# A change to a kernel

A Trainium2 kernel in Tile. Each change is traced through the code before it is run; then its result is given, and at the end why.

## The inputs

From the reference program:

~~~python
D_MODEL = 1024
BATCH = 1
SEQ = 256
DEPTH = 2
MEM_LEN = 256
N_MIXERS = 4
GROUP_WIDTH = D_MODEL // 4
MIX_WIDTH = N_MIXERS * GROUP_WIDTH
HEAD_DIM = 64
N_HEADS_GROUP = GROUP_WIDTH // HEAD_DIM
NORM_EPS = 1e-6
CONV_WIDTH = 4
LRU_BLOCKS = N_HEADS_GROUP
LRU_C = 8.0
SB_QBLOCK = 128
SSM_HEADS = N_HEADS_GROUP
SSM_HEAD_DIM = HEAD_DIM
SSM_INNER = SSM_HEADS * SSM_HEAD_DIM
SSM_NGROUPS = 2
SSM_STATE = 128
SSM_CHUNK = 128
SSM_CONV_CH = SSM_INNER + 2 * SSM_NGROUPS * SSM_STATE
MOBA_BLOCK = 256
MOBA_TOPK = 3
MOBA_QCHUNK = 32
ROPE_THETA = 10000.0
XATTN_HEADS = 4
XATTN_HEAD_DIM = D_MODEL // XATTN_HEADS
MOE_GROUPS = 4
MOE_EXPERTS_PER_GROUP = 4
MOE_EXPERTS = MOE_GROUPS * MOE_EXPERTS_PER_GROUP
MOE_TOPK = 2
MOE_FF = D_MODEL // 4
IN_SPLITS = (GROUP_WIDTH, GROUP_WIDTH, 3 * GROUP_WIDTH, SSM_INNER, SSM_CONV_CH, SSM_HEADS, 3 * GROUP_WIDTH)
IN_WIDTH = sum(IN_SPLITS)
kernel_name = 'hybrid_hymba_rglru_sb_ssd_moba_hmoe'
~~~

The reference program's inputs, by name, type and shape:

~~~text
x: float32 [1, 256, 1024]
mem: float32 [1, 256, 1024]
mix_norm_g: float32 [2, 1024]
w_in: float32 [2, 1024, 3076]
lru_conv_w: float32 [2, 4, 256]
lru_conv_b: float32 [2, 256]
lru_wr: float32 [2, 4, 64, 64]
lru_br: float32 [2, 256]
lru_wi: float32 [2, 4, 64, 64]
lru_bi: float32 [2, 256]
lru_lambda: float32 [2, 256]
ssm_conv_w: float32 [2, 4, 768]
ssm_conv_b: float32 [2, 768]
ssm_dt_bias: float32 [2, 4]
ssm_a_log: float32 [2, 4]
ssm_d: float32 [2, 4]
group_norm_g: float32 [2, 1024]
w_out: float32 [2, 1024, 1024]
xattn_norm_g: float32 [2, 1024]
mem_norm_g: float32 [2, 1024]
xattn_wq: float32 [2, 1024, 1024]
xattn_wkv: float32 [2, 1024, 2048]
xattn_wo: float32 [2, 1024, 1024]
ffn_norm_g: float32 [2, 1024]
router_group_w: float32 [2, 1024, 4]
router_group_b: float32 [2, 4]
router_expert_w: float32 [2, 1024, 16]
router_expert_b: float32 [2, 16]
expert_w1: float32 [2, 16, 1024, 256]
expert_w3: float32 [2, 16, 1024, 256]
expert_w2: float32 [2, 16, 256, 1024]
final_norm_g: float32 [1024]
~~~

## The kernel

This version passes the check below. Parts that the changes do not touch are left out, as marked.

~~~python
import math
from contextlib import ExitStack
import numpy as np
import concourse.bass as bass
from concourse import mybir
F32 = mybir.dt.float32
F32R = mybir.dt.float32r
I32 = mybir.dt.int32
AF = mybir.ActivationFunctionType
ALU = mybir.AluOpType
AX = mybir.AxisListType
ET = mybir.EngineType
PS = bass.MemoryType.PSUM
P = 128
D = 1024
T = 256
DEPTH = 2
NK = D // P
EPS = 1e-6
NE = 16
CAP = 64
NPAIR = NE // 2
NAMES = (["xs", "B", "C", "z", "lx", "lg", "bq", "bk", "mq", "mk", "mv"] + [f"o{g}" for g in range(4)]
         + [f"k{h}" for h in range(4)] + [f"v{h}" for h in range(4)] + [f"q{h}" for h in range(4)] + [f"wo{h}" for h in range(4)]
         + [f"e{e}{c}" for e in range(NE) for c in "abc"])
CHUNK = {n: i for i, n in enumerate(NAMES)}
NCHUNK = len(NAMES)
NV = 260
HL = 3
PRM = {}
_o = 0
for _n, _w in (("g_mix", 8), ("g_x", 8), ("g_mem", 8), ("g_ffn", 8), ("g_grp", 8), ("lcw", 8), ("lcb", 2), ("lbr", 2),
               ("lbi", 2), ("lam", 2), ("scw", 24), ("scb", 6), ("dsk", 2), ("dtb", 4), ("alog", 4), ("rb", 20),
               ("wr", 256), ("wi", 256), ("wrt", 160)):
    PRM[_n] = (_o, _o + _w)
    _o += _w
NPRM = _o
CST = {}
_o = 0
for _n, _w in (("ident", 128), ("gt", 128), ("ge", 128), ("lt", 128), ("le", 128), ("ones", 128), ("rot", 128), ("cos", 256),
               ("sin", 256), ("neg", 128), ("iota", 64), ("rank", 4)):
    CST[_n] = (_o, _o + _w)
    _o += _w
NCST = _o
def constants():
    c = np.zeros((P, NCST), np.float32)
    def put(n, v):
        c[:, CST[n][0]:CST[n][1]] = v
    p, f = np.arange(P)[:, None], np.arange(P)[None, :]
    put("ident", p == f)
    put("gt", p > f)
    put("ge", p >= f)
    put("lt", p < f)
    put("le", p <= f)
    put("ones", 1.0)
    rot = np.zeros((P, P), np.float32)
    for b in range(0, P, 64):
        for i in range(32):
            rot[b + 32 + i, b + i] = -1.0
            rot[b + i, b + 32 + i] = 1.0
    put("rot", rot)
    half = 32
    inv = np.power(np.float32(10000.0), -np.arange(half, dtype=np.float32) / np.float32(half)).astype(np.float32)
    ang = (np.arange(T, dtype=np.float32)[:, None] * inv[None, :]).astype(np.float32)
    put("cos", np.tile(np.cos(ang).T, (4, 1)))
    put("sin", np.tile(np.sin(ang).T, (4, 1)))
    put("neg", np.where(f > p, np.float32(-1e30), np.float32(0)))
    put("iota", np.broadcast_to(np.arange(1, 65, dtype=np.float32), (P, 64)))
    put("rank", np.broadcast_to(np.arange(4, 0, -1, dtype=np.float32), (P, 4)))
    return c
def body(tc, nc, a, dbg=None):
    V, A, G, TE = nc.vector, nc.scalar, nc.gpsimd, nc.tensor
    dbg = dbg or (lambda *x: None)
    def fb(ap):
        return ap.bitcast(F32)
    with ExitStack() as es:
        def pool(name, **kw):
            return es.enter_context(tc.tile_pool(name=name, **kw))
        cp = pool("const", bufs=1)
        sp = pool("state", bufs=1)
# ... lines 81 to 83 left out
        tp = pool("opT", bufs=1)
        kp = pool("scr", bufs=1)
        sm = pool("small", bufs=2)
        pp = pool("psum", bufs=8, space=PS)
        def ps():
            return pp.tile([P, 512], F32, name="ps", tag="ps")
        cst = cp.tile([P, NCST], F32, name="cst")
        nc.scalar.dma_start(cst, a["cst"])
        def C(n):
            return cst[:, CST[n][0]:CST[n][1]]
        ident = C("ident")
        half2 = cp.tile([P, 2], F32, name="half2")
        G.memset(half2, -0.5)
        tiny = cp.tile([P, 1], F32, name="tiny")
        G.memset(tiny, 1e-36)
        cnt = cp.tile([P, DEPTH, NE], F32, name="cnt")
        def run(rounds, dq):
            x = sp.tile([P, 2, D], F32, name="x")
            dq.dma_start(x, a["x"].rearrange("(b p) d -> p b d", p=P))
            last = []
            def after(ins, to):
                tc.add_manual_dep(ins.ins, to.ins.name, mybir.DependencyInfo(mybir.DependencyClass.NoSync, mybir.DependencyReason.DATA),
                                  reason="pieces in order")
            def big(tag):
                return kp.tile([P, 2048], F32, name=tag, tag=tag)
            def t2():
                return kp.tile([P, 2, T], F32, name="t2", tag="t2", bufs=8)
            def t1(n=256):
                return kp.tile([P, n], F32, name="t1", tag="t1", bufs=4)
            def chunk(l, n, into=None):
                w = wp.tile([P, NK * NV], F32, name="w", tag="w") if into is None else into
                if n == "bv":
                    dq.dma_start(w, a["wv"][l])
                else:
                    w = w[:, 0:2048]
                    dq.dma_start(w, a["ws"][l * NCHUNK + CHUNK[n]])
                return w
            def power(ms):
                r = sm.tile([P, 2], F32, name="rstd")
                G.tensor_tensor(r, ms, half2, op=ALU.pow)
                return r
            def norm(src, xn):
                ss = sm.tile([P, 2], F32, name="ss")
                A.activation(xn[:, 0, :], src[:, 0, :], AF.Square, accum_out=ss[:, 0:1])
                V.scalar_tensor_tensor(xn[:, 1, :], src[:, 1, :], 1.0, src[:, 1, :], op0=ALU.mult, op1=ALU.mult,
                                       accum_out=ss[:, 1:2])
                V.tensor_scalar(ss, ss, 1.0 / D, EPS, op0=ALU.mult, op1=ALU.add)
                r = power(ss)
                A.activation(xn[:, 0, :], src[:, 0, :], AF.Copy, scale=r[:, 0:1])
                V.tensor_scalar(xn[:, 1, :], src[:, 1, :], r[:, 1:2], None, op0=ALU.mult)
                return r
            def rows2(tag):
                return big(tag).rearrange("p (b d) -> p b d", b=2)
            def transposed(xn):
                for kk in range(NK // 2):
                    t = ps().rearrange("p (a t) -> p a t", a=2)
                    for i in range(2):
                        for b in range(2):
                            k = 2 * kk + i
                            TE.transpose(t[:, i, b * P:(b + 1) * P], xn[:, b, k * P:(k + 1) * P], ident)
                    for i in range(2):
                        yield 2 * kk + i, t[:, i, :]
            def split(hi, lo, src, scale=None):
                if scale is None:
                    return A.activation(hi, src, AF.Copy), V.tensor_tensor(lo, src, fb(hi), op=ALU.subtract)
                return (A.activation(hi, src, AF.Copy, scale=scale),
                        V.scalar_tensor_tensor(lo, src, scale, fb(hi), op0=ALU.mult, op1=ALU.subtract))
            def normT(src, g, h, tag):
                xn = rows2(tag)
                norm(src, xn)
                for k, t in transposed(xn):
                    split(h[0][:, k, :], h[1][:, k, :], t, g[:, k:k + 1])
                return h
            def opT():
                return tp.tile([P, NK, T], F32R, name="th"), tp.tile([P, NK, T], F32R, name="tl")
            def parts():
                return yp.tile([P, 2, T], F32R, name="yh"), yp.tile([P, 2, T], F32R, name="yl")
            def wsplit(w):
                n = w.shape[-1]
                wh = hp.tile([P, 2 * NV], F32R, name="wh", tag="wh")[:, 0:n]
                wl = hp.tile([P, 2 * NV], F32R, name="wl", tag="wl")[:, 0:n]
                for ins in split(wh, wl, w):
                    if len(last) >= HL:
                        after(ins, last[-HL])
                return wh, wl
            def proj_fm(w, h):
                o = ps().rearrange("p (a t) -> p a t", a=2)
                for c in range(4):
                    wh, wl = wsplit(w[:, c * 512:(c + 1) * 512])
                    for k in range(2):
                        kk = 2 * c + k
                        for j in range(2):
                            f = slice(k * 256 + j * P, k * 256 + (j + 1) * P)
                            first = kk == 0 and j == 0
                            TE.matmul(o[:, j, :], wh[:, f], h[0][:, kk, :], start=first, stop=False, skip_group_check=True)
                            TE.matmul(o[:, j, :], wh[:, f], h[1][:, kk, :], start=False, stop=False, skip_group_check=True)
                            mm = TE.matmul(o[:, j, :], wl[:, f], h[0][:, kk, :], start=False, stop=kk == NK - 1, skip_group_check=True)
                    last.append(mm)
                return o
            def proj_tm(w, n, h):
                if n > 256:
                    o = [ps()[:, 0:n] for _ in range(2)]
                else:
                    bank = ps()
                    o = [bank[:, 0:n], bank[:, n:2 * n]]
                for c in range(4):
                    wh, wl = wsplit(w[:, 2 * c * n:2 * (c + 1) * n])
                    for k in range(2):
                        kk = 2 * c + k
                        f = slice(k * n, (k + 1) * n)
                        for b in range(2):
                            t = slice(b * P, (b + 1) * P)
                            first = kk == 0 and (b == 0 or n > 256)
                            TE.matmul(o[b], h[0][:, kk, t], wh[:, f], start=first, stop=False, skip_group_check=True)
                            TE.matmul(o[b], h[0][:, kk, t], wl[:, f], start=False, stop=False, skip_group_check=True)
                            mm = TE.matmul(o[b], h[1][:, kk, t], wh[:, f], start=False, stop=kk == NK - 1, skip_group_check=True)
                    last.append(mm)
                return o
            def proj_out(w, y, r=None):
                for n in range(2):
                    o = [ps(), ps()]
                    for k in range(2):
                        p = 2 * n + k
                        wh, wl = wsplit(w[:, p * 512:(p + 1) * 512])
                        for b in range(2):
                            t = slice(b * P, (b + 1) * P)
                            TE.matmul(o[b], y[0][:, k, t], wh, start=k == 0, stop=False)
                            TE.matmul(o[b], y[0][:, k, t], wl, start=False, stop=False)
                            mm = TE.matmul(o[b], y[1][:, k, t], wh, start=False, stop=k == 1)
                        last.append(mm)
                    for b in range(2):
                        s = x[:, b, n * 512:(n + 1) * 512]
                        if r is None:
                            V.tensor_tensor(s, s, o[b], op=ALU.add)
                        else:
                            V.scalar_tensor_tensor(s, o[b], r[:, b:b + 1], s, op0=ALU.mult, op1=ALU.add)
            def log1p(out, e, n, name):
                d = sm.tile([P, n], F32, name=name + "d")
                V.tensor_scalar(d, e, 2.0, None, op0=ALU.add)
                r = sm.tile([P, n], F32, name=name + "r")
                V.reciprocal(r, d)
                s = sm.tile([P, n], F32, name=name + "s")
                V.tensor_tensor(s, e, r, op=ALU.mult)
                q = sm.tile([P, n], F32, name=name + "q")
                V.tensor_tensor(q, s, s, op=ALU.mult)
                h = sm.tile([P, n], F32, name=name + "h")
                V.tensor_scalar(h, q, 1.0 / 17, None, op0=ALU.mult)
                for k in (15, 13, 11, 9, 7, 5, 3):
                    V.scalar_tensor_tensor(h, h, 1.0 / k, q, op0=ALU.add, op1=ALU.mult)
                V.scalar_tensor_tensor(h, h, 1.0, s, op0=ALU.add, op1=ALU.mult)
                V.tensor_scalar(out, h, 2.0, None, op0=ALU.mult)
            prms = {}
            def params(l):
                prm = cp.tile([P, NPRM], F32, name="prm", bufs=2)
                G.dma_start(prm, a["prm"][l])
                prms[l] = prm
            def par(l, n):
                return prms[l][:, PRM[n][0]:PRM[n][1]]
            mems = {}
            def memory(l):
                m = rows2("bv")
                G.dma_start(m, a["mem"].rearrange("(b p) d -> p b d", p=P))
                mT = sp.tile([P, NK, T], F32R, name="mTh"), sp.tile([P, NK, T], F32R, name="mTl")
                mems[l] = dict(mT=normT(m, par(l, "g_mem"), mT, "OT"))
                mems[l]["k"] = sp.tile([P, NK, T], F32, name="kT")
                mems[l]["v"] = sp.tile([P, 2, D], F32, name="vm")
            def memory_key(l, h):
                o = proj_fm(chunk(l, f"k{h}"), mems[l]["mT"])
                A.copy(mems[l]["k"][:, 2 * h:2 * h + 2, :], o)
            def memory_value(l, h):
                o = proj_tm(chunk(l, f"v{h}"), 256, mems[l]["mT"])
                for b in range(2):
                    A.copy(mems[l]["v"][:, b, h * 256:(h + 1) * 256], o[b])
            def rows(h):
                return slice(64 * (h % 2), 64 * (h % 2) + 64)
            def at(h):
                return 2 * (h % 2) + h // 2
            def mixers(l, fill):
                def pr(n):
                    return par(l, n)
                prm = prms[l]
                sw2 = sm.tile([P, 30], F32, name="sw2")
                V.tensor_scalar(sw2, prm[:, PRM["scw"][0]:PRM["scb"][1]], 0.5, None, op0=ALU.mult)
                lb2 = sm.tile([P, 4], F32, name="lb2")
                V.tensor_scalar(lb2, prm[:, PRM["lbr"][0]:PRM["lbi"][1]], 0.5, None, op0=ALU.mult)
                c4 = sm.tile([P, 2], F32, name="c4")
                e2 = sm.tile([P, 2], F32, name="e2")
                A.activation(e2, pr("lam"), AF.Abs)
                A.activation(e2, e2, AF.Exp, scale=-1.0)
                log1p(c4, e2, 2, "lp")
                V.scalar_tensor_tensor(c4, pr("lam"), 0.0, c4, op0=ALU.min, op1=ALU.subtract)
                V.tensor_scalar(c4, c4, 4.0, None, op0=ALU.mult)
                negA = sm.tile([P, 4], F32, name="negA")
                A.activation(negA, pr("alog"), AF.Exp)
                V.tensor_scalar(negA, negA, -1.0, None, op0=ALU.mult)
                h = normT(x, pr("g_mix"), opT(), "xn")
                def conv(dst, o, w, b):
                    V.tensor_scalar(dst, o, w[:, 3:4], b, op0=ALU.mult, op1=ALU.add)
                    for s in (1, 2, 3):
                        V.scalar_tensor_tensor(dst[:, s:], o[:, :T - s], w[:, 3 - s:4 - s], dst[:, s:], op0=ALU.mult, op1=ALU.add)
                def group(gi, yg):
                    sq = t2()
                    A.activation(sq, yg, AF.Square)
                    o = ps()
                    for b in range(2):
                        for j in range(2):
                            TE.matmul(o[:, b:b + 1], sq[:, j, b * P:(b + 1) * P], C("ones")[:, 0:1], start=j == 0, stop=j == 1)
                    ms = sm.tile([P, 2], F32, name="gms")
                    V.tensor_scalar(ms, o[:, 0:2], 1.0 / T, EPS, op0=ALU.mult, op1=ALU.add)
                    r = power(ms)
                    y = parts()
                    for j in range(2):
                        k = 2 * gi + j
                        split(y[0][:, j, :], y[1][:, j, :], yg[:, j, :], pr("g_grp")[:, k:k + 1])
                    return y, r
                if l == 0:
                    fill(2)
                bv = big("bv")
                vb = bv[:, 1024:1536].rearrange("p (b f) -> p b f", b=2)
                vd = bv[:, 1536:2048].rearrange("p (b f) -> p b f", b=2)
                o = proj_tm(chunk(l, "bv"), NV, h)
                v = sm.tile([P, 2, 4], F32, name="dtv")
                for b in range(2):
                    V.tensor_tensor(v[:, b, :], o[b][:, 256:260], pr("dtb"), op=ALU.add)
                    A.copy(vb[:, b, :], o[b][:, 0:256])
                vf = v.rearrange("p b h -> p (b h)")
                e8 = sm.tile([P, 8], F32, name="e8")
                A.activation(e8, vf, AF.Abs)
                A.activation(e8, e8, AF.Exp, scale=-1.0)
                dt = sm.tile([P, 8], F32, name="dt")
                log1p(dt, e8, 8, "dp")
                V.scalar_tensor_tensor(dt, vf, 0.0, dt, op0=ALU.max, op1=ALU.add)
                Ac = sm.tile([P, 2, 4], F32, name="Ac")
                V.tensor_tensor(Ac, dt.rearrange("p (b h) -> p b h", b=2), negA[:, None, :].to_broadcast([P, 2, 4]), op=ALU.mult)
                Acf = Ac.rearrange("p b h -> p (b h)")
                bg = big("S")
                xbc = bg[:, 0:1536].rearrange("p (i t) -> p i t", i=6)
                Xc = bg[:, 1536:2048].rearrange("p (b h d) -> p b h d", b=2, h=4)
                for c, n in enumerate(("xs", "B", "C")):
                    o = proj_fm(chunk(l, n), h)
                    for j in range(2):
                        i = 2 * c + j
                        conv(xbc[:, i, :], o[:, j, :], sw2[:, 4 * i:4 * i + 4], sw2[:, 24 + i:25 + i])
                    sl = slice(2 * c, 2 * c + 2)
                    th = t2()
                    A.activation(th, xbc[:, sl, :], AF.Tanh)
                    V.scalar_tensor_tensor(xbc[:, sl, :], th, 1.0, xbc[:, sl, :], op0=ALU.add, op1=ALU.mult)
                xs, Bf, Cf = xbc[:, 0:2, :], xbc[:, 2:4, :], xbc[:, 4:6, :]
                bg = big("qT")
                LA = bg[:, 0:1024].rearrange("p (i t) -> p i t", i=8)
                L = bg[:, 1024:2048].rearrange("p (b h t) -> p b h t", b=2, h=4)
                V.tensor_tensor(LA, C("gt")[:, None, :].to_broadcast([P, 8, P]), Acf[:, :, None].to_broadcast([P, 8, P]), op=ALU.mult)
                for b in range(2):
                    o = ps().rearrange("p (h t) -> p h t", h=4)
# ... lines 338 to 345 left out
                CB = bg[:, 512:1024].rearrange("p (h t) -> p h t", h=4)
# ... lines 347 to 388 left out
                    V.scalar_tensor_tensor(yc[:, j, :], xs[:, j, :], pr("dsk")[:, j:j + 1], o[:, j, :], op0=ALU.mult, op1=ALU.add)
# ... lines 390 to 399 left out
                for j in range(2):
                    conv(xc[:, j, :], o[:, j, :], pr("lcw")[:, 4 * j:4 * j + 4], pr("lcb")[:, j:j + 1])
                for gi, (wn, dst) in enumerate((("wr", tr), ("wi", ti))):
                    o = ps().rearrange("p (a t) -> p a t", a=2)
                    for j in range(2):
                        TE.matmul(o[:, j, :], pr(wn)[:, j * P:(j + 1) * P], xc[:, j, :], start=True, stop=True)
                    for j in range(2):
                        A.activation(dst[:, j, :], o[:, j, :], AF.Tanh, scale=0.5, bias=lb2[:, 2 * gi + j:2 * gi + j + 1])
                V.scalar_tensor_tensor(xc, ti, 1.0, xc, op0=ALU.add, op1=ALU.mult)
                for j in range(2):
                    V.tensor_scalar(tr[:, j, :], tr[:, j, :], 1.0, c4[:, j:j + 1], op0=ALU.add, op1=ALU.mult)
                og = proj_fm(chunk(l, "lg"), h)
                ge = t2()
                A.activation(ge, og, AF.Square)
                V.tensor_scalar(ge, ge, 0.044715, 1.0, op0=ALU.mult, op1=ALU.add)
                V.tensor_tensor(ge, ge, og, op=ALU.mult)
                A.activation(ge, ge, AF.Tanh, scale=math.sqrt(2.0 / math.pi))
                V.scalar_tensor_tensor(ge, ge, 1.0, og, op0=ALU.add, op1=ALU.mult)
                A.activation(av, tr, AF.Exp)
# ... lines 419 to 436 left out
                SEG = ((0, 0), (1, 1), (0, 1))
# ... lines 438 to 468 left out
                def pv(w, vt):
                    o = ps().rearrange("p (j t) -> p j t", j=2)
                    for hd in range(4):
                        q = rows(hd)
                        f = slice(64 * hd, 64 * hd + 64)
                        TE.matmul(o[q, hd // 2, 0:P], vt[:, 0, f], w[:, 0, at(hd), :], start=True, stop=True)
                        TE.matmul(o[q, hd // 2, P:], vt[:, 0, f], w[:, 2, at(hd), :], start=True, stop=False)
                        TE.matmul(o[q, hd // 2, P:], vt[:, 1, f], w[:, 1, at(hd), :], start=False, stop=True)
                    return o
# ... lines 478 to 513 left out
                nm = sm.tile([P, 8], F32, name="nm")
                V.tensor_reduce(nm[:, 0:4], s0, axis=AX.X, op=ALU.max, negate=True)
                V.tensor_reduce(nm[:, 4:8], s1, axis=AX.X, op=ALU.max, negate=True)
                su = sm.tile([P, 8], F32, name="su")
# ... lines 518 to 535 left out
                dbg(f"yd{l}", yd)
                proj_out(chunk(l, "o1"), *group(1, yb))
                fill(1)
                proj_out(chunk(l, "o3"), *group(3, yd))
                fill(3 if l == 0 else 1)
            def attend(l):
                kT, vm = mems[l]["k"], mems[l]["v"]
                h = normT(x, par(l, "g_x"), opT(), "xn")
                ys = []
                for hd in range(4):
                    qT = t2()
                    A.activation(qT, proj_fm(chunk(l, f"q{hd}"), h), AF.Copy, scale=1.0 / 16)
                    o = ps().rearrange("p (b t) -> p b t", b=2)
                    for b in range(2):
                        for c in range(2):
                            TE.matmul(o[:, b, :], qT[:, c, b * P:(b + 1) * P], kT[:, 2 * hd + c, :], start=c == 0, stop=c == 1)
                    nm = sm.tile([P, 2], F32, name="xnm")
                    V.tensor_reduce(nm, o, axis=AX.X, op=ALU.max, negate=True)
                    su = sm.tile([P, 2], F32, name="xsu")
                    p = t2()
                    for b in range(2):
                        A.activation(p[:, b, :], o[:, b, :], AF.Exp, bias=nm[:, b:b + 1], accum_out=su[:, b:b + 1])
                    V.reciprocal(su, su)
                    for b in range(2):
                        V.tensor_scalar(p[:, b, :], p[:, b, :], su[:, b:b + 1], None, op0=ALU.mult)
                    o = ps().rearrange("p (m t) -> p m t", m=2)
                    for mb in range(2):
                        for b in range(2):
                            TE.transpose(o[:, mb, b * P:(b + 1) * P], p[:, b, mb * P:(mb + 1) * P], ident)
                    pT = t2()
                    V.tensor_copy(pT, o)
                    o = ps().rearrange("p (c t) -> p c t", c=2)
                    for c in range(2):
                        for mb in range(2):
                            f = hd * 256 + c * P
                            TE.matmul(o[:, c, :], vm[:, mb, f:f + P], pT[:, mb, :], start=mb == 0, stop=mb == 1)
                    y = parts()
                    split(y[0], y[1], o)
                    ys.append(y)
                    if hd:
                        proj_out(chunk(l, f"wo{hd - 1}"), ys[hd - 1])
                proj_out(chunk(l, "wo3"), ys[3])
            def route(l):
# ... lines 579 to 592 left out
                lg = sm.tile([P, 2, 20], F32, name="lg")
                for b in range(2):
                    V.scalar_tensor_tensor(lg[:, b, :], o[:, b * 20:(b + 1) * 20], r[:, b:b + 1], par(l, "rb"), op0=ALU.mult, op1=ALU.add)
                dbg(f"lg{l}", lg)
                n4 = [0]
                def bc(t):
                    return t[:, :, :, None].to_broadcast([P, 2, t.shape[2], 4])
                def argmax(src, ng):
                    n4[0] += 1
                    nm = f"am{n4[0]}"
                    mx = sm.tile([P, 2, ng], F32, name=nm + "mx")
                    V.tensor_reduce(mx, src, axis=AX.X, op=ALU.max)
                    eq = sm.tile([P, 2, ng, 4], F32, name=nm + "eq")
                    V.tensor_tensor(eq, src, bc(mx), op=ALU.is_equal)
                    V.tensor_tensor(eq, eq, C("rank")[:, None, None, :].to_broadcast([P, 2, ng, 4]), op=ALU.mult)
                    km = sm.tile([P, 2, ng], F32, name=nm + "km")
                    V.tensor_reduce(km, eq, axis=AX.X, op=ALU.max)
                    V.tensor_tensor(eq, eq, bc(km), op=ALU.is_equal)
                    return eq, mx
# ... lines 612 to 614 left out
                le2 = sm.tile([P, 2, 4, 4], F32, name="le2")
# ... lines 616 to 619 left out
                asg = sm.tile([P, 2, NE], F32, name="asg")
# ... lines 621 to 627 left out
                pos = sm.tile([P, 2, NE], F32, name="pos")
                V.scalar_tensor_tensor(pos, o[:, :2 * NE].rearrange("p (b e) -> p b e", b=2), 1.0, asg, op0=ALU.add, op1=ALU.mult)
                nh = tp.tile([P, 2, D], F32R, name="nh", tag="th")
                nl = tp.tile([P, 2, D], F32R, name="nl", tag="tl")
                for b in range(2):
                    split(nh[:, b, :], nl[:, b, :], xn[:, b, :])
                dg = sm.tile([P, 2, 4], F32, name="dg")
                V.tensor_tensor(dg, lg[:, :, 0:4], mg.to_broadcast([P, 2, 4]), op=ALU.subtract)
                A.activation(dg, dg, AF.Exp)
                pg = sm.tile([P, 2, 1], F32, name="pg")
# ... lines 638 to 640 left out
                w1 = sm.tile([P, 2, 4], F32, name="w1")
# ... lines 642 to 650 left out
                cm = sm.tile([P, 2, NE, 2], F32R, name="cm")
# ... lines 652 to 659 left out
            def experts(l, rnd, extras, nh, nl, pos, cm):
                gf = par(l, "g_ffn")
                if rnd:
                    sh = sm.tile([P, 2, NE], F32, name="sh")
                    V.tensor_scalar(sh, pos, float(-CAP * rnd), None, op0=ALU.add)
                else:
                    sh = pos
                S, XT = [], []
                for qr in range(4):
                    s = yp.tile([P, 2, 4, CAP], F32R, name="S", tag=("yh", "yl")[qr % 2])
                    V.tensor_tensor(s, C("iota")[:, None, None, :].to_broadcast([P, 2, 4, CAP]),
                                    sh[:, :, 4 * qr:4 * qr + 4, None].to_broadcast([P, 2, 4, CAP]), op=ALU.is_equal)
                    s = s.rearrange("p b e c -> p b (e c)")
                    S.append(s)
                    Xa = big(("S", "OT", "xn", "qT")[qr]).rearrange("p (k s) -> p k s", k=NK)
                    for kk in range(NK // 2):
                        o = ps().rearrange("p (a t) -> p a t", a=2)
                        for i in range(2):
                            k = 2 * kk + i
                            for n, (b, src) in enumerate(((0, nh), (0, nl), (1, nh), (1, nl))):
                                TE.matmul(o[:, i, :], src[:, b, k * P:(k + 1) * P], s[:, b, :],
                                          start=n == 0 and i == 0, stop=n == 3, skip_group_check=True)
                        A.activation(Xa[:, 2 * kk, :], o[:, 0, :], AF.Copy, scale=gf[:, 2 * kk:2 * kk + 1])
                        V.tensor_scalar(Xa[:, 2 * kk + 1, :], o[:, 1, :], gf[:, 2 * kk + 1:2 * kk + 2], None, op0=ALU.mult)
                    XT.append(Xa)
                j = 0
                acc = [[ps() for _ in range(2)] for _ in range(2)]
                for q in range(NPAIR):
                    Xa, sq = XT[q // 2], S[q // 2]
                    f = (q % 2) * P
                    ws = [[], []]
                    for c in "abc":
                        for s in range(2):
                            u = j % (6 + len(extras)) - 6
                            ws[s].append(chunk(l, f"e{2 * q + s}{c}", big(extras[u]) if u >= 0 else None))
                            j += 1
                    o = ps()
                    for k in range(NK):
                        for s in range(2):
                            w = ws[s][k // 4][:, (k % 4) * 512:(k % 4 + 1) * 512]
                            TE.matmul(o[s * 64:(s + 1) * 64, :], Xa[:, k, f + s * 64:f + s * 64 + 64], w, start=k == 0, stop=k == NK - 1)
                    u = ps()
                    for b in range(2):
                        TE.transpose(u[:, b * P:(b + 1) * P], fb(sq[:, b, f:f + P]), ident)
                    OT = yp.tile([P, T], F32R, name="OT", tag="ot")
# ... lines 705 to 709 left out
                    cs = sm.tile([P, 1], F32, name="cs")
# ... lines 711 to 722 left out
                    for n in range(2):
# ... lines 724 to 729 left out
                        for b in range(2):
                            for src in (yh, yl):
                                mm = TE.matmul(acc[b][n], OT[:, b * P:(b + 1) * P], src,
                                               start=q == 0 and src is yh, stop=q == NPAIR - 1 and src is yl)
                        last.append(mm)
                for b in range(2):
                    for n in range(2):
                        s = x[:, b, n * 512:(n + 1) * 512]
                        V.tensor_tensor(s, s, acc[b][n], op=ALU.add)
            params(0)
            memory(0)
            kv = [(l, n, h) for l in range(DEPTH) for n in "kv" for h in range(4)]
            def fill(n):
                for _ in range(n):
                    l, n, h = kv.pop(0)
                    (memory_key if n == "k" else memory_value)(l, h)
            for l in range(DEPTH):
                mixers(l, fill)
                dbg(f"x1_{l}", x)
                attend(l)
                dbg(f"x2_{l}", x)
                nxt = l + 1 < DEPTH
                if nxt:
                    params(l + 1)
                    memory(l + 1)
                routed = route(l)
                if nxt:
                    fill(4)
                for rnd in range(rounds):
                    experts(l, rnd, ["bv"], *routed)
                dbg(f"x3_{l}", x)
            xn = rows2("xn")
            norm(x, xn)
            fg = sm.tile([P, NK], F32, name="fg")
            dq.dma_start(fg, a["fng"])
            dia = big("qT").rearrange("p (k f) -> p k f", k=16)[:, 0:NK, :]
            V.tensor_tensor(dia, ident[:, None, :].to_broadcast([P, NK, P]), fg[:, :, None].to_broadcast([P, NK, P]), op=ALU.mult)
            for n in range(2):
# ... lines 768 to 774 left out
        most = cp.tile([1, 1], F32, name="most")
        V.tensor_reduce(most, cnt[0:1].rearrange("p l e -> p (l e)"), axis=AX.X, op=ALU.max)
        over = cp.tile([1, 1], I32, name="over")
        V.tensor_scalar(over, most, float(CAP), None, op0=ALU.is_gt)
# ... lines 779 to 781 left out
def pack(inputs):
    def col(v):
        return v.reshape(-1, P).T
    def fm(w):
        return w.reshape(NK, P, -1).transpose(1, 0, 2).reshape(P, -1)
    def tm(w):
        return [w[c * 512:(c + 1) * 512].reshape(4, P, 512).transpose(1, 0, 2).reshape(P, 2048) for c in range(2)]
    def rows(w):
        return w.reshape(2, P, 2, 512).transpose(1, 2, 0, 3).reshape(P, 2048)
    f = {k: np.asarray(v) for k, v in inputs.items()}
    ws = np.empty((DEPTH * NCHUNK, P, 2048), np.float32)
    wv = np.empty((DEPTH, P, NK * NV), np.float32)
    prm = np.zeros((DEPTH, P, NPRM), np.float32)
    for l in range(DEPTH):
        w, kv = f["w_in"][l], f["xattn_wkv"][l]
        ch = {}
        for n, c in (("xs", 1536), ("B", 1792), ("C", 2048), ("z", 1280), ("lx", 0), ("lg", 256), ("bq", 512), ("bk", 768),
                     ("mq", 2308), ("mk", 2564), ("mv", 2820)):
            ch[n] = fm(w[:, c:c + 256])
        wv[l] = fm(np.concatenate([w[:, 1024:1280], w[:, 2304:2308]], axis=1))
        for h in range(4):
            c = slice(h * 256, (h + 1) * 256)
# ... lines 804 to 808 left out
        for e in range(NE):
            ch[f"e{e}a"], ch[f"e{e}b"] = tm(np.concatenate([f["expert_w1"][l, e], f["expert_w3"][l, e]], axis=1))
            ch[f"e{e}c"] = rows(f["expert_w2"][l, e])
        for n, c in ch.items():
            ws[l * NCHUNK + CHUNK[n]] = c
        def put(n, v):
            prm[l][:, PRM[n][0]:PRM[n][1]] = v
        put("g_mix", col(f["mix_norm_g"][l]))
        put("g_x", col(f["xattn_norm_g"][l]))
        put("g_mem", col(f["mem_norm_g"][l]))
        put("g_ffn", col(f["ffn_norm_g"][l]))
        put("g_grp", col(f["group_norm_g"][l]))
        put("lcw", f["lru_conv_w"][l].reshape(4, 2, P).transpose(2, 1, 0).reshape(P, 8))
        put("lcb", col(f["lru_conv_b"][l]))
        put("lbr", col(f["lru_br"][l]))
# ... lines 824 to 831 left out
        for n, k in (("wr", "lru_wr"), ("wi", "lru_wi")):
            bd = np.zeros((P, 2, P), np.float32)
            for h in range(4):
                s = slice(64 * (h % 2), 64 * (h % 2) + 64)
                bd[s, h // 2, s] = f[k][l, h]
            put(n, bd.reshape(P, 256))
        put("wrt", fm(np.concatenate([f["router_group_w"][l], f["router_expert_w"][l]], axis=1)))
    return {
        "x": f["x"].reshape(T, D), "mem": f["mem"].reshape(T, D), "ws": ws, "wv": wv, "prm": prm,
        "fng": col(f["final_norm_g"]), "cst": constants(),
    }
def kernel(**inputs):
    import concourse.bacc as bacc
    import concourse.tile as tile
    from concourse.bass_utils import run_bass_kernel_spmd
    nc = bacc.Bacc("TRN2", target_bir_lowering=False, num_devices=1)
    arrays, a = {}, {}
    for name, v in pack(inputs).items():
        arrays[f"in_{name}"] = np.ascontiguousarray(v)
        a[name] = nc.dram_tensor(f"in_{name}", v.shape, F32, kind="ExternalInput").ap()
    a["out"] = nc.dram_tensor("out_y", (T, D), F32, kind="ExternalOutput").ap()
    with tile.TileContext(nc) as tc:
        body(tc, nc, a)
    r = run_bass_kernel_spmd(nc, [arrays], core_ids=[0])
    return r.results[0]["out_y"].reshape(1, T, D)
~~~

## The check

Each version is built for the chip and then run in the instruction-level simulator with its race detector on. The run must end, and the outputs must be finite and agree with the reference within bounds. A version can fail by a data race, a semaphore race, a deadlock, NaN or inf, wrong values, a read of memory that it has not written, or a refusal by the build. The simulator fills memory that was never written with NaN and refuses most reads of bytes that still belong to an earlier tile. Tile gives a tile its slot at its first write; tiles of one tag take their slots in the order in which the code first writes them, while other ready work may be reordered; a deadlock over slots is found when the kernel is built.

## Change 1, to the kernel above

~~~diff
--- before.py
+++ after.py
@@ -30,11 +30,12 @@
 PRM = {}
 _o = 0
 for _n, _w in (("g_mix", 8), ("g_x", 8), ("g_mem", 8), ("g_ffn", 8), ("g_grp", 8), ("lcw", 8), ("lcb", 2), ("lbr", 2),
-               ("lbi", 2), ("lam", 2), ("scw", 24), ("scb", 6), ("dsk", 2), ("dtb", 4), ("alog", 4), ("rb", 20),
-               ("wr", 256), ("wi", 256), ("wrt", 160)):
+               ("lbi", 2), ("lam", 2), ("scw", 24), ("scb", 6), ("dsk", 2), ("dtb", 4), ("alog", 4), ("rb", 20)):
     PRM[_n] = (_o, _o + _w)
     _o += _w
 NPRM = _o
+PW = {"wr": (0, 256), "wi": (256, 512), "wrt": (512, 672)}
+NPW = 672
 CST = {}
 _o = 0
 for _n, _w in (("ident", 128), ("gt", 128), ("ge", 128), ("lt", 128), ("le", 128), ("ones", 128), ("rot", 128), ("cos", 256),
@@ -88,7 +89,6 @@
         def ps():
             return pp.tile([P, 512], F32, name="ps", tag="ps")
         cst = cp.tile([P, NCST], F32, name="cst")
-        nc.scalar.dma_start(cst, a["cst"])
         def C(n):
             return cst[:, CST[n][0]:CST[n][1]]
         ident = C("ident")
@@ -99,7 +99,10 @@
         cnt = cp.tile([P, DEPTH, NE], F32, name="cnt")
         def run(rounds, dq):
             x = sp.tile([P, 2, D], F32, name="x")
-            dq.dma_start(x, a["x"].rearrange("(b p) d -> p b d", p=P))
+            for b in range(2):
+                dq.dma_start(x[:, b, :], a["x"][b * P:(b + 1) * P, :])
+            if rounds == 1:
+                dq.dma_start(cst, a["cst"])
             last = []
             def after(ins, to):
                 tc.add_manual_dep(ins.ins, to.ins.name, mybir.DependencyInfo(mybir.DependencyClass.NoSync, mybir.DependencyReason.DATA),
@@ -232,25 +235,45 @@
                     V.scalar_tensor_tensor(h, h, 1.0 / k, q, op0=ALU.add, op1=ALU.mult)
                 V.scalar_tensor_tensor(h, h, 1.0, s, op0=ALU.add, op1=ALU.mult)
                 V.tensor_scalar(out, h, 2.0, None, op0=ALU.mult)
-            prms = {}
-            def params(l):
-                prm = cp.tile([P, NPRM], F32, name="prm", bufs=2)
-                G.dma_start(prm, a["prm"][l])
-                prms[l] = prm
+            prm = cp.tile([P, DEPTH, NPRM], F32, name="prm")
+            dq.dma_start(prm, a["prm"].rearrange("l p n -> p l n"))
+            pws = {}
+            def weights(l):
+                pws[l] = cp.tile([P, NPW], F32, name="pw")
+                dq.dma_start(pws[l], a["pw"][l])
             def par(l, n):
-                return prms[l][:, PRM[n][0]:PRM[n][1]]
+                if n in PW:
+                    return pws[l][:, PW[n][0]:PW[n][1]]
+                return prm[:, l, PRM[n][0]:PRM[n][1]]
+            sw2 = sm.tile([P, DEPTH, 30], F32, name="sw2")
+            V.tensor_scalar(sw2, prm[:, :, PRM["scw"][0]:PRM["scb"][1]], 0.5, None, op0=ALU.mult)
+            lb2 = sm.tile([P, DEPTH, 4], F32, name="lb2")
+            V.tensor_scalar(lb2, prm[:, :, PRM["lbr"][0]:PRM["lbi"][1]], 0.5, None, op0=ALU.mult)
+            lam = prm[:, :, PRM["lam"][0]:PRM["lam"][1]]
+            c4 = sm.tile([P, DEPTH, 2], F32, name="c4")
+            e2 = sm.tile([P, DEPTH, 2], F32, name="e2")
+            A.activation(e2, lam, AF.Abs)
+            A.activation(e2, e2, AF.Exp, scale=-1.0)
+            log1p(c4.rearrange("p l n -> p (l n)"), e2.rearrange("p l n -> p (l n)"), 2 * DEPTH, "lp")
+            V.scalar_tensor_tensor(c4, lam, 0.0, c4, op0=ALU.min, op1=ALU.subtract)
+            V.tensor_scalar(c4, c4, 4.0, None, op0=ALU.mult)
+            negA = sm.tile([P, DEPTH, 4], F32, name="negA")
+            A.activation(negA, prm[:, :, PRM["alog"][0]:PRM["alog"][1]], AF.Exp)
+            V.tensor_scalar(negA, negA, -1.0, None, op0=ALU.mult)
             mems = {}
             def memory(l):
-                m = rows2("bv")
-                G.dma_start(m, a["mem"].rearrange("(b p) d -> p b d", p=P))
+                m = rows2("xn")
+                dq.dma_start(m, a["mem"].rearrange("(b p) d -> p b d", p=P))
                 mT = sp.tile([P, NK, T], F32R, name="mTh"), sp.tile([P, NK, T], F32R, name="mTl")
                 mems[l] = dict(mT=normT(m, par(l, "g_mem"), mT, "OT"))
-                mems[l]["k"] = sp.tile([P, NK, T], F32, name="kT")
-                mems[l]["v"] = sp.tile([P, 2, D], F32, name="vm")
             def memory_key(l, h):
+                if h == 0:
+                    mems[l]["k"] = sp.tile([P, NK, T], F32, name="kT")
                 o = proj_fm(chunk(l, f"k{h}"), mems[l]["mT"])
                 A.copy(mems[l]["k"][:, 2 * h:2 * h + 2, :], o)
             def memory_value(l, h):
+                if h == 0:
+                    mems[l]["v"] = sp.tile([P, 2, D], F32, name="vm")
                 o = proj_tm(chunk(l, f"v{h}"), 256, mems[l]["mT"])
                 for b in range(2):
                     A.copy(mems[l]["v"][:, b, h * 256:(h + 1) * 256], o[b])
@@ -261,21 +284,6 @@
             def mixers(l, fill):
                 def pr(n):
                     return par(l, n)
-                prm = prms[l]
-                sw2 = sm.tile([P, 30], F32, name="sw2")
-                V.tensor_scalar(sw2, prm[:, PRM["scw"][0]:PRM["scb"][1]], 0.5, None, op0=ALU.mult)
-                lb2 = sm.tile([P, 4], F32, name="lb2")
-                V.tensor_scalar(lb2, prm[:, PRM["lbr"][0]:PRM["lbi"][1]], 0.5, None, op0=ALU.mult)
-                c4 = sm.tile([P, 2], F32, name="c4")
-                e2 = sm.tile([P, 2], F32, name="e2")
-                A.activation(e2, pr("lam"), AF.Abs)
-                A.activation(e2, e2, AF.Exp, scale=-1.0)
-                log1p(c4, e2, 2, "lp")
-                V.scalar_tensor_tensor(c4, pr("lam"), 0.0, c4, op0=ALU.min, op1=ALU.subtract)
-                V.tensor_scalar(c4, c4, 4.0, None, op0=ALU.mult)
-                negA = sm.tile([P, 4], F32, name="negA")
-                A.activation(negA, pr("alog"), AF.Exp)
-                V.tensor_scalar(negA, negA, -1.0, None, op0=ALU.mult)
                 h = normT(x, pr("g_mix"), opT(), "xn")
                 def conv(dst, o, w, b):
                     V.tensor_scalar(dst, o, w[:, 3:4], b, op0=ALU.mult, op1=ALU.add)
@@ -296,15 +304,13 @@
                         k = 2 * gi + j
                         split(y[0][:, j, :], y[1][:, j, :], yg[:, j, :], pr("g_grp")[:, k:k + 1])
                     return y, r
-                if l == 0:
-                    fill(2)
                 bv = big("bv")
                 vb = bv[:, 1024:1536].rearrange("p (b f) -> p b f", b=2)
                 vd = bv[:, 1536:2048].rearrange("p (b f) -> p b f", b=2)
                 o = proj_tm(chunk(l, "bv"), NV, h)
                 v = sm.tile([P, 2, 4], F32, name="dtv")
                 for b in range(2):
-                    V.tensor_tensor(v[:, b, :], o[b][:, 256:260], pr("dtb"), op=ALU.add)
+                    V.tensor_tensor(v[:, b, :], o[b][:, 256:260], par(l, "dtb"), op=ALU.add)
                     A.copy(vb[:, b, :], o[b][:, 0:256])
                 vf = v.rearrange("p b h -> p (b h)")
                 e8 = sm.tile([P, 8], F32, name="e8")
@@ -314,7 +320,7 @@
                 log1p(dt, e8, 8, "dp")
                 V.scalar_tensor_tensor(dt, vf, 0.0, dt, op0=ALU.max, op1=ALU.add)
                 Ac = sm.tile([P, 2, 4], F32, name="Ac")
-                V.tensor_tensor(Ac, dt.rearrange("p (b h) -> p b h", b=2), negA[:, None, :].to_broadcast([P, 2, 4]), op=ALU.mult)
+                V.tensor_tensor(Ac, dt.rearrange("p (b h) -> p b h", b=2), negA[:, l, None, :].to_broadcast([P, 2, 4]), op=ALU.mult)
                 Acf = Ac.rearrange("p b h -> p (b h)")
                 bg = big("S")
                 xbc = bg[:, 0:1536].rearrange("p (i t) -> p i t", i=6)
@@ -323,11 +329,13 @@
                     o = proj_fm(chunk(l, n), h)
                     for j in range(2):
                         i = 2 * c + j
-                        conv(xbc[:, i, :], o[:, j, :], sw2[:, 4 * i:4 * i + 4], sw2[:, 24 + i:25 + i])
+                        conv(xbc[:, i, :], o[:, j, :], sw2[:, l, 4 * i:4 * i + 4], sw2[:, l, 24 + i:25 + i])
                     sl = slice(2 * c, 2 * c + 2)
                     th = t2()
                     A.activation(th, xbc[:, sl, :], AF.Tanh)
                     V.scalar_tensor_tensor(xbc[:, sl, :], th, 1.0, xbc[:, sl, :], op0=ALU.add, op1=ALU.mult)
+                if l == 0:
+                    memory(0)
                 xs, Bf, Cf = xbc[:, 0:2, :], xbc[:, 2:4, :], xbc[:, 4:6, :]
                 bg = big("qT")
                 LA = bg[:, 0:1024].rearrange("p (i t) -> p i t", i=8)
@@ -404,10 +412,10 @@
                     for j in range(2):
                         TE.matmul(o[:, j, :], pr(wn)[:, j * P:(j + 1) * P], xc[:, j, :], start=True, stop=True)
                     for j in range(2):
-                        A.activation(dst[:, j, :], o[:, j, :], AF.Tanh, scale=0.5, bias=lb2[:, 2 * gi + j:2 * gi + j + 1])
+                        A.activation(dst[:, j, :], o[:, j, :], AF.Tanh, scale=0.5, bias=lb2[:, l, 2 * gi + j:2 * gi + j + 1])
                 V.scalar_tensor_tensor(xc, ti, 1.0, xc, op0=ALU.add, op1=ALU.mult)
                 for j in range(2):
-                    V.tensor_scalar(tr[:, j, :], tr[:, j, :], 1.0, c4[:, j:j + 1], op0=ALU.add, op1=ALU.mult)
+                    V.tensor_scalar(tr[:, j, :], tr[:, j, :], 1.0, c4[:, l, j:j + 1], op0=ALU.add, op1=ALU.mult)
                 og = proj_fm(chunk(l, "lg"), h)
                 ge = t2()
                 A.activation(ge, og, AF.Square)
@@ -537,7 +545,7 @@
                 proj_out(chunk(l, "o1"), *group(1, yb))
                 fill(1)
                 proj_out(chunk(l, "o3"), *group(3, yd))
-                fill(3 if l == 0 else 1)
+                fill(3 if l == 0 else 2)
             def attend(l):
                 kT, vm = mems[l]["k"], mems[l]["v"]
                 h = normT(x, par(l, "g_x"), opT(), "xn")
@@ -671,7 +679,7 @@
                                     sh[:, :, 4 * qr:4 * qr + 4, None].to_broadcast([P, 2, 4, CAP]), op=ALU.is_equal)
                     s = s.rearrange("p b e c -> p b (e c)")
                     S.append(s)
-                    Xa = big(("S", "OT", "xn", "qT")[qr]).rearrange("p (k s) -> p k s", k=NK)
+                    Xa = big(("S", "OT")[qr % 2]).rearrange("p (k s) -> p k s", k=NK)
                     for kk in range(NK // 2):
                         o = ps().rearrange("p (a t) -> p a t", a=2)
                         for i in range(2):
@@ -691,7 +699,8 @@
                     for c in "abc":
                         for s in range(2):
                             u = j % (6 + len(extras)) - 6
-                            ws[s].append(chunk(l, f"e{2 * q + s}{c}", big(extras[u]) if u >= 0 else None))
+                            into = extras[u][0].tile([P, 2048], F32, name=extras[u][1], tag=extras[u][1]) if u >= 0 else None
+                            ws[s].append(chunk(l, f"e{2 * q + s}{c}", into))
                             j += 1
                     o = ps()
                     for k in range(NK):
@@ -736,8 +745,7 @@
                     for n in range(2):
                         s = x[:, b, n * 512:(n + 1) * 512]
                         V.tensor_tensor(s, s, acc[b][n], op=ALU.add)
-            params(0)
-            memory(0)
+            weights(0)
             kv = [(l, n, h) for l in range(DEPTH) for n in "kv" for h in range(4)]
             def fill(n):
                 for _ in range(n):
@@ -750,13 +758,14 @@
                 dbg(f"x2_{l}", x)
                 nxt = l + 1 < DEPTH
                 if nxt:
-                    params(l + 1)
                     memory(l + 1)
                 routed = route(l)
                 if nxt:
-                    fill(4)
+                    fill(2)
                 for rnd in range(rounds):
-                    experts(l, rnd, ["bv"], *routed)
+                    experts(l, rnd, [(kp, "bv"), (kp, "qT"), (kp, "xn")] + [(sp, t) for t in (("vm",) if nxt else ("vm", "kT", "mTh", "mTl"))], *routed)
+                if nxt:
+                    weights(l + 1)
                 dbg(f"x3_{l}", x)
             xn = rows2("xn")
             norm(x, xn)
@@ -792,6 +801,7 @@
     ws = np.empty((DEPTH * NCHUNK, P, 2048), np.float32)
     wv = np.empty((DEPTH, P, NK * NV), np.float32)
     prm = np.zeros((DEPTH, P, NPRM), np.float32)
+    pw = np.zeros((DEPTH, P, NPW), np.float32)
     for l in range(DEPTH):
         w, kv = f["w_in"][l], f["xattn_wkv"][l]
         ch = {}
@@ -812,7 +822,10 @@
         for n, c in ch.items():
             ws[l * NCHUNK + CHUNK[n]] = c
         def put(n, v):
-            prm[l][:, PRM[n][0]:PRM[n][1]] = v
+            if n in PW:
+                pw[l][:, PW[n][0]:PW[n][1]] = v
+            else:
+                prm[l][:, PRM[n][0]:PRM[n][1]] = v
         put("g_mix", col(f["mix_norm_g"][l]))
         put("g_x", col(f["xattn_norm_g"][l]))
         put("g_mem", col(f["mem_norm_g"][l]))
@@ -837,7 +850,7 @@
             put(n, bd.reshape(P, 256))
         put("wrt", fm(np.concatenate([f["router_group_w"][l], f["router_expert_w"][l]], axis=1)))
     return {
-        "x": f["x"].reshape(T, D), "mem": f["mem"].reshape(T, D), "ws": ws, "wv": wv, "prm": prm,
+        "x": f["x"].reshape(T, D), "mem": f["mem"].reshape(T, D), "ws": ws, "wv": wv, "prm": prm, "pw": pw,
         "fng": col(f["final_norm_g"]), "cst": constants(),
     }
 def kernel(**inputs):
@@ -850,7 +863,7 @@
         arrays[f"in_{name}"] = np.ascontiguousarray(v)
         a[name] = nc.dram_tensor(f"in_{name}", v.shape, F32, kind="ExternalInput").ap()
     a["out"] = nc.dram_tensor("out_y", (T, D), F32, kind="ExternalOutput").ap()
-    with tile.TileContext(nc) as tc:
+    with tile.TileContext(nc, schedule_with_timeline_sim=True) as tc:
         body(tc, nc, a)
     r = run_bass_kernel_spmd(nc, [arrays], core_ids=[0])
     return r.results[0]["out_y"].reshape(1, T, D)
~~~

### Trace

1. The diff in order.
- `PRM` loses wr, wi, wrt; `PW` holds them at 0:256, 256:512, 512:672.
- The `cst` load moves into `run`, under `rounds == 1`. `x` loads in two halves.
- `prm` becomes one `[P, DEPTH, NPRM]` tile; `weights(l)` fills tag `pw` in `cp`, one slot.
- sw2, lb2, c4, e2, negA gain a layer axis and move out of `mixers`.
- `memory` takes "xn" for "bv"; `kT` and `vm` are made at h == 0.
- `fill(2)` at l == 0 goes; `memory(0)` comes after the three convolutions; the closing `fill` becomes 3 or 2.
- In `experts`, Xa uses tags `("S", "OT")[qr % 2]`; extras become (pool, tag) pairs, among them qT, xn, vm, kT, mTh, mTl.
- `fill(4)` becomes `fill(2)`; `weights(l + 1)` follows the experts.
- `pack` adds `pw`; the TileContext gets a scheduling flag.

2. Is each parameter written under its name before use? `put` sends a name in `PW` to `pw`, others to `prm`; `par` splits the same way. The widths 256 + 256 + 160 make 672. `a["prm"].rearrange("l p n -> p l n")` puts partition p, layer l at `prm[p, l, :]`, matching `prm[:, l, ...]`. `weights(0)` precedes `mixers(0)`. `kernel` makes a DRAM tensor for every packed entry, so `a["pw"]` exists. Closed.

3. Does `pw` with one slot block? The visible readers of wr and wi lie in `mixers(0)`; wrt belongs to the router, whose lines are partly left out. `weights(1)` is called after `route(0)` and the experts, so its load waits only on reads earlier in the code. No cycle appears.

4. Are the layer-axis operands legal? sw2 is `[P, 2, 30]` from scw to scb, 24 + 6 columns; `sw2[:, l, 24 + i:25 + i]` is a `[P, 1]` scalar. c4 and e2 flatten to 4 columns, and log1p gets n = 4. `negA[:, l, None, :]` broadcasts to `[P, 2, 4]`. All are SBUF operands on VectorE or ScalarE. Closed.

5. Does `memory(0)` disturb a live tile? The earlier "xn" held the normalised x, and its last reads are the transposes inside `normT`, already in the code. "OT" receives the memory norm. S, with xbc, is not touched. No fault here.

6. Do the `fill` calls still cover eight entries before `attend(0)`? In the passing code the visible calls at l = 0 are 2 + 1 + 3 = 6. `attend(0)` reads all of `vm`, so eight are needed, while a ninth would call `memory_key(1, 0)` before `mems[1]` exists. The left-out lines of `mixers` therefore supply two at l = 0. After the change the sum is 2 + 1 + 3 = 6, popping k0 to k3, v0, v1. At hd = 2 `attend(0)` reads `vm[:, mb, 512:640]`, which `memory_value(0, 2)` would write; that entry is popped only after `memory(1)`. This inference rests on the left-out lines being unchanged. On that basis it is a read of unwritten bytes when the kernel runs.

7. Can `Xa` share two tags among four groups? The lines are `Xa = big(("S", "OT")[qr % 2])` and `XT.append(Xa)`, in the loop over qr = 0..3; the loop over q, which reads `Xa, sq = XT[q // 2], S[q // 2]`, starts after all four. `big` passes no bufs and `kp` has `bufs=1`, so each tag has one slot.
- qr = 0: XT[0] takes the slot of S.
- qr = 1: XT[1] takes the slot of OT.
- qr = 2: XT[2] needs S. XT[0] is released after its last reader, the matmuls `Xa[:, k, f + s * 64:...]` of q = 0 and q = 1.
- qr = 3: XT[3] needs OT. XT[1] is read by q = 2 and q = 3.
- Last reads: q = 6 and q = 7 take XT[3].
So writes of a later group wait on readers written further down the code.

8. Can the scheduler bring q = 0 and q = 1 ahead of the blocked evacuations? The `ps` tag is the test: `pp` has eight slots, and every `ps()` carries tag "ps".
- qr = 0 and qr = 1 use four tiles each, all evacuated to XT[0] and XT[1], so their banks come free.
- qr = 2, kk = 0..3: four tiles. Each is drained only by `A.activation(Xa[:, 2 * kk, :], ...)` and the matching `V.tensor_scalar`, which write XT[2] and wait for S. Four banks stay held.
- qr = 3, kk = 0..3: four more tiles, waiting for OT. Eight banks are held.
- q = 0: `o = ps()` is the next tile of the tag to be first written. The `acc` tiles are created earlier but first written later, in the n loop. So `o` needs a ninth bank.
Tiles of one tag get slots in the code's order of first writes, so `o` cannot overtake the qr = 2 and qr = 3 tiles.

9. Is the cycle closed? XT[2] waits for XT[0]'s release; that waits for the matmuls of q = 0 into `o`; `o` waits for a bank; each bank waits for an evacuation into XT[2] or XT[3]. XT[3] waits for XT[1], read only at q = 2 and q = 3, after q = 0. The `s` tiles could only stop sooner, since S[0] is also read in q = 0 by the transposes. Their slot count in `yp` is in left-out lines, but no count opens the cycle. The left-out lines of `experts` lie inside the q body, after `o`'s matmuls, and cannot free a bank for them. In the passing code the four tags S, OT, xn, qT let every group drain before q = 0, which is what the change removes.

10. Do the remaining extras add faults? The added tiles are 2048 float32 per partition, 8 KiB, equal to `vm`, `kT` and each mT tile (8 × 256 × 4 bytes). At l = 0 only `vm` is lent from `sp`, so `mT` of the next layer stays. qT and xn are no longer Xa tags, so lending them suits step 7's change. Nothing further is needed.

11. Weighing. The slot cycle of steps 7 to 9 is met on every schedule in the first `experts` call and is found when the kernel is built. The missing fills of step 6 would show only when a built kernel runs, and rest on an inference. The forecast is a deadlock over the S and OT slots and the eight `ps` banks, at the build.

Verdict before the run: it deadlocks (chance of passing: 3 in 100).

### Result

The version deadlocked.

~~~text
DeadlockException: Deadlock detected!
Tile bv_3321 (needed by I-3322, InstDMACopy from kernel.py::122) is waiting for a slot of tag 'bv' (without tag= or offset=, a tile's tag is its name) of pool 'scr' (bufs=1); all of that tag's slots are held by bv_3238.
Tile qT_3323 (needed by I-3324, InstDMACopy from kernel.py::122) is waiting for a slot of tag 'qT' (without tag= or offset=, a tile's tag is its name) of pool 'scr' (bufs=1); all of that tag's slots are held by qT_3240.
Tile xn_3388 (needed by I-3389, InstDMACopy from kernel.py::122) is waiting for a slot of tag 'xn' (without tag= or offset=, a tile's tag is its name) of pool 'scr' (bufs=1); all of that tag's slots are held by xn_3242.
Tile w_3246 (needed by I-3247, InstDMACopy from kernel.py::122) is waiting for a slot of tag 'w' (without tag= or offset=, a tile's tag is its name) of pool 'wring' (bufs=6); all of that tag's slots are held by w_3163, w_3165, w_3167, w_3169, w_3171, w_3173.
Tile mTh_6584 (needed by I-6585, InstDMACopy from kernel.py::122) is waiting for a slot of tag 'mTh' (without tag= or offset=, a tile's tag is its name) of pool 'state' (bufs=1); all of that tag's slots are held by mTh_2665.
Tile mTl_6649 (needed by I-6650, InstDMACopy from kernel.py::122) is waiting for a slot of tag 'mTl' (without tag= or offset=, a tile's tag is its name) of pool 'state' (bufs=1); all of that tag's slots are held by mTl_2666.
Tile vm_3390 (needed by I-3391, InstDMACopy from kernel.py::122) is waiting for a slot of tag 'vm' (without tag= or offset=, a tile's tag is its name) of pool 'state' (bufs=1); all of that tag's slots are held by vm_3244.
Tile S_3067 (needed by I-3077, InstActivation from kernel.py::690) is waiting for a slot of tag 'S' (without tag= or offset=, a tile's tag is its name) of pool 'scr' (bufs=1); all of that tag's slots are held by S_2973.
[cut]
~~~

## Trying a fix

Steps 7 to 9 found this: S_3067 is XT[2], whose only slot S_2973, XT[0], holds; the rest of that line is cut. Each group must be built beside its own pairs. Step 6's short fill count, inferred partly from left-out lines, is mended too, from what kv still holds.

~~~diff
--- before.py
+++ after.py
@@ -546,5 +546,5 @@
                 fill(1)
                 proj_out(chunk(l, "o3"), *group(3, yd))
-                fill(3 if l == 0 else 2)
+                fill(len(kv) - 8 * (DEPTH - 1 - l))
             def attend(l):
                 kT, vm = mems[l]["k"], mems[l]["v"]
@@ -674,5 +674,5 @@
                     sh = pos
                 S, XT = [], []
-                for qr in range(4):
+                def gather(qr):
                     s = yp.tile([P, 2, 4, CAP], F32R, name="S", tag=("yh", "yl")[qr % 2])
                     V.tensor_tensor(s, C("iota")[:, None, None, :].to_broadcast([P, 2, 4, CAP]),
@@ -694,4 +694,6 @@
                 acc = [[ps() for _ in range(2)] for _ in range(2)]
                 for q in range(NPAIR):
+                    if q % 2 == 0:
+                        gather(q // 2)
                     Xa, sq = XT[q // 2], S[q // 2]
                     f = (q % 2) * P
~~~

XT[2] now comes after the pairs q = 0 and q = 1 that read XT[0], so no group waits on later code. Four acc banks leave four for the gathers and pairs, each drained without a later slot. The closing fill leaves eight entries at l = 0 and none at l = 1. The risks are hidden faults: the lent vm, kT and mT slots, the moved memory(0), and the left-out slot counts of yp. None shows one on paper. Chance of passing: 77 in 100.

The patched version passed the check.

The run confirms the patched version as a whole at the check; it was not run on a chip. No run tested the `fill` hunk alone, so it is not proven; its need rests on the trace's inference about left-out calls. The patch cures the slot fault for the check. "Each group must be built beside its own pairs" is stricter than the slots need: XT[0] and XT[1] take the two slots first and could both be written before the pairs, as in the change. Only XT[2] and XT[3] replace a group whose readers stood later in the code. "the rest of that line is cut" is false: the line ends at "held by S_2973."; later lines are missing.

## Why change 1 failed

The rule is Tile's: a slot is given at first write, in code order within a tag. A group that replaces another in a one-slot tag waits for all readers of the old group. Readers that stand later in the code may still be run first, but not if the slots of a tag that they need are all held by the blocked groups, or if a tile of the blocked group that is not yet written comes before theirs in that tag's order. Here the matmuls of q = 0 need a `ps` bank after the eight of the blocked groups. Written after those readers, as in the patch, a group cannot block them. In the first kernel the tags S, OT, xn and qT gave each group its own slot.

The `fill` calls follow another rule: a column must be written, in code order, before it is read, and `attend(l)` reads all of its layer's value columns.

On a chip. The build stops while the instructions are being ordered, so no program exists and nothing reaches a chip.

The trace in hindsight. Steps 7 to 9 decided it and hold. The message confirms the S link; the `ps` link was derived from the code and no printed line shows it.

Step 6 rests on left-out `fill` calls, inferred to be two in layer 0. That fault was not run alone. In the patched version `fill(len(kv) - 8 * (DEPTH - 1 - l))` pops whatever of the layer remains, so it does not depend on that inference. Step 9's doubt about the slot count of `yp` changes nothing, since the first-write order of `ps` holds either way.

To carry over. When a change makes several produced groups share fewer one-slot tags, check whether each later group is written after the last readers of the tile it replaces. Where it is not, count the tiles of other tags, PSUM banks among them, that the blocked groups hold before those readers need one.
